# A change to a kernel

A Trainium2 kernel in Tile. Each change is traced through the code before it is run; then its result is given, and at the end why.

## The inputs

From the reference program:

~~~python
D_MODEL = 2048
BATCH = 1
SEQ = 256
DEPTH = 1
N_META = 16
HEAD_DIM = 64
RWKV_HEADS = 16
RWKV_WIDTH = RWKV_HEADS * HEAD_DIM
FOX_HEADS = 16
FOX_WIDTH = FOX_HEADS * HEAD_DIM
DECAY_LORA = 96
AAA_LORA = 96
GATE_LORA = 256
D_FF = -(-8 * D_MODEL // (3 * 256)) * 256
Q_BLOCK = 128
RMS_EPS = 1e-6
GN_EPS = 64e-5
ATTN_SCALE = HEAD_DIM ** -0.5
RWKV_SPLITS = (RWKV_WIDTH, 2 * RWKV_WIDTH, 3 * RWKV_WIDTH,
               3 * RWKV_WIDTH + DECAY_LORA, 3 * RWKV_WIDTH + DECAY_LORA + AAA_LORA)
RWKV_COLS = 3 * RWKV_WIDTH + DECAY_LORA + AAA_LORA + GATE_LORA
FOX_SPLITS = (FOX_WIDTH, 2 * FOX_WIDTH, 3 * FOX_WIDTH)
FOX_COLS = 3 * FOX_WIDTH + FOX_HEADS
N_IN = RWKV_COLS + FOX_COLS + 2 * D_MODEL
kernel_name = 'hybrid_rwkv7_fox_meta_gated_block'
F32 = jnp.float32
_drawn_inputs = setup_inputs
def setup_inputs(seed: int = 0) -> dict:
    key = jax.random.key(seed)
    ks = jax.random.split(key, 24)
    nrm = lambda k, shape, scale: jax.random.normal(k, shape, F32) * scale
    Dp = DEPTH
    return {
        'x': nrm(ks[0], (BATCH, SEQ, D_MODEL), 1.0),
        'meta_tokens': nrm(ks[1], (N_META, D_MODEL), 1.0),
        'norm1_g': 1.0 + nrm(ks[2], (Dp, D_MODEL), 0.05),
        'w_in': nrm(ks[3], (Dp, D_MODEL, N_IN), D_MODEL ** -0.5),
        'rwkv_mu': jax.random.uniform(ks[4], (Dp, RWKV_COLS), F32, 0.0, 1.0),
        'rwkv_w0': jax.random.uniform(ks[5], (Dp, RWKV_WIDTH), F32, -5.0, -1.0),
        'rwkv_w2': nrm(ks[6], (Dp, DECAY_LORA, RWKV_WIDTH), 0.5 * DECAY_LORA ** -0.5),
        'rwkv_a0': nrm(ks[7], (Dp, RWKV_WIDTH), 0.1),
        'rwkv_a2': nrm(ks[8], (Dp, AAA_LORA, RWKV_WIDTH), 0.5 * AAA_LORA ** -0.5),
        'rwkv_g2': nrm(ks[9], (Dp, GATE_LORA, RWKV_WIDTH), GATE_LORA ** -0.5),
        'rwkv_k_k': 0.85 + nrm(ks[10], (Dp, RWKV_WIDTH), 0.05),
        'rwkv_k_a': 1.0 + nrm(ks[11], (Dp, RWKV_WIDTH), 0.05),
        'rwkv_r_k': nrm(ks[12], (Dp, RWKV_HEADS, HEAD_DIM), 0.1),
        'rwkv_gn_w': 1.0 + nrm(ks[13], (Dp, RWKV_WIDTH), 0.05),
        'rwkv_gn_b': nrm(ks[14], (Dp, RWKV_WIDTH), 0.01),
        'fox_q_norm_g': 1.0 + nrm(ks[15], (Dp, HEAD_DIM), 0.05),
        'fox_k_norm_g': 1.0 + nrm(ks[16], (Dp, HEAD_DIM), 0.05),
        'fox_f_bias': jax.random.uniform(ks[17], (Dp, FOX_HEADS), F32, 1.0, 4.0),
        'w_branch_a': nrm(ks[18], (Dp, RWKV_WIDTH, D_MODEL), RWKV_WIDTH ** -0.5),
        'w_branch_b': nrm(ks[19], (Dp, FOX_WIDTH, D_MODEL), FOX_WIDTH ** -0.5),
        'w_o': nrm(ks[20], (Dp, D_MODEL, D_MODEL), D_MODEL ** -0.5),
        'norm2_g': 1.0 + nrm(ks[21], (Dp, D_MODEL), 0.05),
        'w_gate_up': nrm(ks[22], (Dp, D_MODEL, 2 * D_FF), D_MODEL ** -0.5),
        'w_down': nrm(ks[23], (Dp, D_FF, D_MODEL), D_FF ** -0.5),
    }
def setup_inputs(seed=0):
    import zlib
    import numpy as np
    out = dict(_drawn_inputs(seed))
    spreads = {}
    factors = {'rwkv_w2': 6.449,
     'rwkv_a0': 4.238,
     'rwkv_k_k': 21.54,
     'rwkv_k_a': 3.464,
     'rwkv_gn_w': 3.502,
     'rwkv_gn_b': 28.693,
     'fox_q_norm_g': 7.979,
     'fox_k_norm_g': 5.95}
    for name, (base, spread) in spreads.items():
        noise = np.random.default_rng([zlib.crc32(name.encode()), seed]).standard_normal(out[name].shape)
        drawn = base * np.exp(spread * noise) if base else spread * noise
        out[name] = __import__('jax').numpy.asarray(drawn.astype(out[name].dtype))
    for name, factor in factors.items():
        out[name] = (out[name] * factor).astype(out[name].dtype)
    return out
~~~

## The kernel

This version passes the check below. Parts that the changes do not touch are left out, as marked.

~~~python
import math
from contextlib import ExitStack
import concourse.bass as bass
import concourse.tile as tile
from concourse import mybir
from concourse._compat import with_exitstack
from concourse.masks import make_identity
F32 = mybir.dt.float32
F32R = mybir.dt.float32r
I32 = mybir.dt.int32
AF = mybir.ActivationFunctionType
ALU = mybir.AluOpType
AX = mybir.AxisListType
PSUM = bass.MemoryType.PSUM
DRAM = bass.MemoryType.DRAM
P = 128
D = 2048
NMETA = 16
T = 256
L = NMETA + T
HD = 64
MR = HD + NMETA
W = 1024
DFF = 5632
RMS_EPS = 1e-6
GN_EPS = 64e-5
KAPPA = math.exp(-0.5)
NEG = -1.0e30
R1, R2 = 0.703952253, 2.38924456
ROOT = 0.375 * R1
KT = D // P
C_FOX = 3520
C_FL = 6592
C_GATE = 6608
RAWB = 3
WB = 3
ZB = 6
MB = 4
EB = 8
GATEB = 3
PSM = 4
LANES = 112
BETWEEN = 2
MIX = 0.47
HOP = 3050
PREP = 5200
LANE = 24000
GAP = 250
LERP = 2800
BIAS = 7000
STEP = 1000
NORM = 4200
SUMS = 2000
X_RS = 1400
X_SPREAD = 1400
X_V = 1900
X_SC = 1600
X_EXP = 1100
X_DIV = 1750
X_PT = 1400
Y_SQ = 1400
Y_SPREAD = 3300
Y_KK = 2900
Y_DECAY = 1400
Y_AB = 4400
Y_MAT = 2900
Y_NEXT = 2300
Y_BONUS = 1200
Y_TRBK = 1400
Y_TRV = 1100
Y_TR0 = 1600
Y_RHS = 1400
Y_U = 1400
Y_XT = 1400
Y_QT = 1200
Y_GN = 1400
FORGET = 14000
@with_exitstack
def hybrid_block(ctx, tc, A, out, dbg=None):
    nc = tc.nc
    dbg = dbg or {}
    x = A["x"][0]
    meta = A["meta_tokens"]
    w_in = A["w_in"][0]
    def dump(name, ap):
        if name in dbg:
            nc.sync.dma_start(dbg[name], ap)
    cp = ctx.enter_context(tc.tile_pool(name="cp", bufs=1))
    wp = ctx.enter_context(tc.tile_pool(name="wp", bufs=1))
    psm = ctx.enter_context(tc.tile_pool(name="psm", bufs=PSM, space=PSUM))
    psa = ctx.enter_context(tc.tile_pool(name="psa", bufs=8 - PSM, space=PSUM))
    dp = ctx.enter_context(tc.tile_pool(name="dp", bufs=1, space=DRAM))
    def main_ps(name):
        return psm.tile([P, 512], F32, tag="main", name=name)
    def aux_ps(name):
        return psa.tile([P, 512], F32, tag="aux", name=name)
    ident = cp.tile([P, P], F32, tag="ident", name="ident")
    make_identity(nc, ident)
    bones = cp.tile([P, P], F32R, tag="bones", name="bones")
    bsum = cp.tile([P, 2], F32, tag="bsum", name="bsum")
    nc.gpsimd.memset(bsum, 0.0)
    mup = cp.tile([P, P], F32, tag="mup", name="mup")
    cmask = cp.tile([P, P], F32, tag="cmask", name="cmask")
# ... lines 104 to 106 left out
    for h in range(2):
        rows = slice(h * HD, (h + 1) * HD)
        nc.gpsimd.memset(bsum[rows, h:h + 1], 1.0)
        nc.gpsimd.memset(mup[rows, :], 1.0)
        for i, op in enumerate((ALU.is_gt, ALU.is_ge)):
            v = mup[rows, i * HD:(i + 1) * HD]
            nc.gpsimd.affine_select(out=v, in_=v, compare_op=op, fill=0.0, base=0,
                                    pattern=[[1, HD]], channel_multiplier=-1)
    for h in range(2):
        nc.gpsimd.tensor_copy(bones[:, h * HD:(h + 1) * HD], bsum[:, h:h + 1].to_broadcast([P, HD]))
    lunit = cp.tile([LANES, 11, 32], F32, tag="lunit", name="lunit")
    nc.gpsimd.memset(lunit, 0.0)
# ... lines 119 to 127 left out
    scanm = cp.tile([P, L], F32, tag="scanm", name="scanm")
    nc.gpsimd.memset(scanm, 1.0)
    nc.gpsimd.memset(scanm[:, 0:1], 0.0)
    nc.gpsimd.memset(scanm[:, NMETA:].rearrange("p (c t) -> p c t", t=HD)[:, :, 0:1], 0.0)
    ones = cp.tile([P, 1], F32, tag="ones", name="ones")
    nc.gpsimd.memset(ones, 1.0)
    xp_pool = tc.tile_pool(name="xp", bufs=1, reuse_waits="tile")
    xp = xp_pool.__enter__()
    xhl = xp.tile([P, KT, 2, L], F32R, tag="xhl", name="xhl")
    xh, xl = xhl[:, :, 0, :], xhl[:, :, 1, :]
    rsb = xp.tile([P, L], F32, tag="rsb", name="rsb")
    lo_pool = tc.tile_pool(name="lo", bufs=1, reuse_waits="tile")
    lo = lo_pool.__enter__()
    y_pool = tc.tile_pool(name="yp", bufs=1, side="right", reuse_waits="tile")
    yp = y_pool.__enter__()
    ya = yp.tile([P, 8, T], F32, tag="ya", name="ya")
    yb = yp.tile([P, 8, T], F32, tag="yb", name="yb")
    fx_pool = tc.tile_pool(name="fx", bufs=1, side="right", reuse_waits="tile")
    fx = fx_pool.__enter__()
    rw_pool = tc.tile_pool(name="rw", bufs=1, side="right", reuse_waits="tile")
    rw = rw_pool.__enter__()
    def et(name):
        return rw.tile([P, 2, L], F32, tag="e", name=name, bufs=EB)
    def ot(name):
        return rw.tile([P, 2, T], F32, tag="o", name=name, bufs=3)
    def mt(name):
        return rw.tile([P, 8, HD], F32, tag="m", name=name, bufs=MB)
    def st_(name):
        return rw.tile([P, 2, HD], F32, tag="s", name=name, bufs=6)
    def nkt(name):
        return rw.tile([P, 2, 8, 2 * HD], F32, tag="nk", name=name, bufs=1)
    def bst(tag, name):
        return rw.tile([P, 2, 8, HD], F32, tag=tag, name=name, bufs=1)
    def s2t(name):
        return rw.tile([P, 2, 2, HD], F32, tag="s2", name=name, bufs=4)
    def zt_(name):
        return rw.tile([P, 274], F32, tag="z", name=name, bufs=ZB)
    n1c = cp.tile([P, KT], F32, tag="n1c", name="n1c")
    n1r = s2t("n1r").rearrange("p a b c -> p (a b c)")[:KT, :P]
    nc.sync.dma_start(n1r, A["norm1_g"][0].rearrange("(r c) -> r c", c=P))
    x0 = nkt("x0").rearrange("p h i c -> p (h i c)")
    x1 = [bst(t, f"x1{t}").rearrange("p h i c -> p (h i c)") for t in ("bt", "sv")]
    xm = [et(f"xm{c}").rearrange("p m t -> p (m t)")[:NMETA, :512] for c in range(4)]
    xt = [(x0[:, c * 512:(c + 1) * 512], x1[c // 2][:, (c % 2) * 512:(c % 2 + 1) * 512], xm[c]) for c in range(4)]
    def xload(c):
        for t in range(2):
            nc.sync.dma_start(xt[c][t], x[t * P:(t + 1) * P, c * 512:(c + 1) * 512])
        nc.sync.dma_start(xt[c][2], meta[:, c * 512:(c + 1) * 512])
    xload(0)
    ss1 = cp.tile([P, 3, 4], F32, tag="ss1", name="ss1")
    rs1 = cp.tile([P, 3], F32, tag="rs1", name="rs1")
    ms1 = cp.tile([P, 3], F32, tag="ms1", name="ms1")
    eps1 = cp.tile([P, 3], F32, tag="eps1", name="eps1")
    nc.gpsimd.memset(ss1, 1.0)
    def xT(k):
        pt = aux_ps(f"xT{k}")
        c, cs = k // 4, slice((k % 4) * P, (k % 4 + 1) * P)
        nc.tensor.transpose(pt[:, 0:NMETA], xt[c][2][:, cs], ident[:NMETA, :NMETA])
        for t in range(2):
            nc.tensor.transpose(pt[:, NMETA + t * P:NMETA + (t + 1) * P], xt[c][t][:, cs], ident)
        nc.scalar.activation(xh[:, k, :], pt[:, :L], AF.Copy, scale=n1c[:, k:k + 1])
        nc.vector.scalar_tensor_tensor(xl[:, k, :], pt[:, :L], n1c[:, k:k + 1], xh[:, k, :].bitcast(F32),
                                       op0=ALU.mult, op1=ALU.subtract)
    def squares(c):
        junk = mt(f"junk{c}").rearrange("p i v -> p (i v)")
        for t in range(3):
            n = P if t < 2 else NMETA
            nc.scalar.activation(junk[:n], xt[c][t], AF.Square, accum_out=ss1[:n, t, c:c + 1])
    def rsqrt_steps(pool, y, x, shape, tag):
        t = pool.tile(shape, F32, tag=tag, name=tag)
        nc.vector.tensor_scalar(y.bitcast(I32), x.bitcast(I32), -0.5, 1595932665.0, op0=ALU.mult, op1=ALU.add)
        nc.vector.tensor_tensor(t, y, y, op=ALU.mult)
        nc.vector.scalar_tensor_tensor(t, x, -1.0, t, op0=ALU.mult, op1=ALU.mult)
        nc.vector.scalar_tensor_tensor(y, t, R2, y, op0=ALU.add, op1=ALU.mult)
        yield STEP
        nc.vector.tensor_tensor(t, y, y, op=ALU.mult)
        nc.vector.scalar_tensor_tensor(t, x, -R1 * R1, t, op0=ALU.mult, op1=ALU.mult)
        nc.vector.scalar_tensor_tensor(t, t, 10.0 / 3.0, t, op0=ALU.add, op1=ALU.mult)
        nc.vector.tensor_scalar(t, t, ROOT, 5.0 * ROOT, op0=ALU.mult, op1=ALU.add)
        nc.vector.tensor_tensor(y, t, y, op=ALU.mult)
        yield STEP
    def rsqrt_small(*args):
        for _ in rsqrt_steps(*args):
            pass
    def rstd1():
        nc.vector.tensor_reduce(ms1, ss1, axis=AX.X, op=ALU.add)
        nc.vector.tensor_scalar(ms1, ms1, 1.0 / D, RMS_EPS, op0=ALU.mult, op1=ALU.add)
        nc.vector.tensor_scalar(eps1, ms1, RMS_EPS, None, op0=ALU.mult)
        rsqrt_small(cp, rs1, ms1, [P, 3], "rst1")
        obs = []
        for t in range(3):
            ob = s2t(f"rb{t}").rearrange("p a b c -> p (a b c)")[:, :P]
            nc.vector.tensor_copy(ob, rs1[:, t:t + 1].to_broadcast([P, P]))
            obs.append(ob)
        def back():
            prb = aux_ps("prb1")[:, :L]
            nc.tensor.transpose(prb[:, 0:NMETA], obs[2][:NMETA], ident[:NMETA, :NMETA])
            for t in range(2):
                nc.tensor.transpose(prb[:, NMETA + t * P:NMETA + (t + 1) * P], obs[t], ident)
            nc.vector.tensor_copy(rsb, prb)
        return back
    vcol = cp.tile([P, P], F32, tag="vcol", name="vcol")
    vrow = s2t("vrow").rearrange("p a b c -> p (a b c)")[:, :P]
    nc.gpsimd.memset(vrow, 0.0)
    rowpos = {}
    nrow = [0]
    def vec_rows(name, ap, n):
        rowpos[name] = nrow[0]
        nc.gpsimd.dma_start(vrow[nrow[0]:nrow[0] + n, :], ap.rearrange("(r c) -> r c", c=P))
        nrow[0] += n
    def vec_part(name, pieces):
        r = nrow[0]
        rowpos[name] = r
        for c0, ap in pieces:
            nc.gpsimd.dma_start(vrow[r:r + 1, c0:c0 + ap.shape[0]], ap.rearrange("(o c) -> o c", o=1))
        nrow[0] += 1
    mu = A["rwkv_mu"][0]
# ... lines 245 to 258 left out
    qk8 = cp.tile([P, 1], F32, tag="qk8", name="qk8")
    def vc(name, i=0):
        c = rowpos[name] + i
        return vcol[:, c:c + 1]
    def columns():
        pv = aux_ps("pvec")
        nc.tensor.transpose(pv[:, :P], vrow, ident)
        nc.vector.tensor_copy(vcol, pv[:, :P])
        nc.vector.tensor_scalar(qk8, vc("q_g"), vc("k_g"), HD ** -0.5, op0=ALU.mult, op1=ALU.mult)
# ... lines 268 to 272 left out
    def wload(parts, n, between=None):
        raw = wp.tile([P, 1024], F32, tag="raw", name="raw", bufs=RAWB)
        wh = wp.tile([P, 1024], F32R, tag="wh", name="wh", bufs=WB)
        wl = wp.tile([P, 1024], F32R, tag="wl", name="wl", bufs=WB)
        res = []
        for prow, c0, shape, srcs in parts:
# ... lines 279 to 283 left out
            def v(t):
                return t[:prow, c0:c0 + size].rearrange(f"p ({names}) -> p {names}", **kw)
# ... lines 286 to 294 left out
    ALL = slice(None)
    def kblock(ap):
        return ap.rearrange("(k p) c -> p k c", p=P)
    def mm3(ps, wh, wl, ah, al, first, last):
        nc.tensor.matmul(ps, wh, ah, start=first, stop=False)
        nc.tensor.matmul(ps, wh, al, start=False, stop=False)
        nc.tensor.matmul(ps, wl, ah, start=False, stop=last)
    pending = []
    streams = []
    clock = [0.0, 0.0, 0.0]
    def spawn(gen, delay):
        streams.append([clock[0] + delay, gen])
    def stage(st):
        try:
            st[0] = clock[0] + (next(st[1]) or HOP)
        except StopIteration:
            streams.remove(st)
    def pe_mm(out_, lhsT, rhs, start, stop):
        clock[2] += 4 * max(lhsT.shape[-1], rhs.free_size()) / 2.4
        nc.tensor.matmul(out_, lhsT, rhs, start=start, stop=stop)
    def pe_tr(out_, in_, ident_):
        clock[2] += P / 2.4
        nc.tensor.transpose(out_, in_, ident_)
    def slot(ns):
        clock[0] += ns
        if clock[0] < clock[1]:
            return
        due = [st for st in streams if st[0] <= clock[0]]
        if due:
            clock[2] = 0.0
            stage(min(due, key=lambda st: st[0]))
            clock[1] = clock[0] + max(GAP, MIX * clock[2])
    def finish_job():
        if pending:
            pending.pop()()
    def run(jobs):
        for load, mul in jobs:
            w = load()
            finish_job()
            pending.append(lambda w=w, mul=mul: mul(w))
    def drain():
        finish_job()
        while streams:
            stage(min(streams, key=lambda st: st[0]))
    def mm2(ps, wh, wl, act, first, last):
        if last:
            nc.tensor.matmul(ps[:, :T], wl, act[:, 0, :], start=False, stop=False)
        nc.tensor.matmul(ps.rearrange("p (a t) -> p a t", a=2), wh, act, start=first, stop=last)
        if not last:
            nc.tensor.matmul(ps[:, :T], wl, act[:, 0, :], start=False, stop=False)
    def halves(dst, ps):
        nc.scalar.activation(dst, ps[:, :T], AF.Copy)
        nc.vector.tensor_tensor(dst, dst, ps[:, T:], op=ALU.add)
    def cm_jobs(wap, nk, act, n0, n, post, alloc=main_ps, name="cm", two=True):
        box = []
        cols = wap.shape[1]
        nm, kb = cols // P, 1024 // cols
        def mk(q):
            def load():
                return wload([(P, 0, [kb, cols], [((ALL,), kblock(wap[q * kb * P:(q + 1) * kb * P, :]))])], 1024)
            def mul(w):
                (wh, wl), = w
                if q == 0:
                    box.extend(alloc(f"{name}_{m}") for m in range(nm))
                for m in range(nm):
                    ms = slice(m * P, (m + 1) * P)
                    for k in range(kb):
                        kt = q * kb + k
                        a = act[:, kt, :, n0:n0 + n]
                        if n == T and two:
                            mm2(box[m], wh[:, k, ms], wl[:, k, ms], a, kt == 0, kt == nk - 1)
                        else:
                            mm3(box[m][:, :n], wh[:, k, ms], wl[:, k, ms], a[:, 0], a[:, 1], kt == 0, kt == nk - 1)
                        slot(3 * n / 2.4)
                if q == nk // kb - 1:
                    post(box)
            return load, mul
        return [mk(q) for q in range(nk // kb)]
    def lerp(ps, rows, mucol, dst, full, later=None):
# ... lines 374 to 386 left out
        def finish():
            nc.vector.scalar_tensor_tensor(dst, d[:rows, :n], mucol, cu, op0=ALU.mult, op1=ALU.add)
            if later is not None:
                later.append(1)
            return
            yield
        if later is None:
            next(finish(), None)
        else:
            spawn(finish(), LERP)
    def split(hi, lo_, src):
        nc.scalar.activation(hi, src, AF.Copy)
        nc.vector.tensor_tensor(lo_, src, hi.bitcast(F32), op=ALU.subtract)
    twh = lo.tile([96, L], F32R, tag="twh", name="twh")
    twl = lo.tile([96, L], F32R, tag="twl", name="twl")
    adh = lo.tile([96, L], F32R, tag="adh", name="adh")
    adl = lo.tile([96, L], F32R, tag="adl", name="adl")
    sgh = lo.tile([P, 2, T], F32R, tag="sgh", name="sgh")
    sgl = lo.tile([P, 2, T], F32R, tag="sgl", name="sgl")
    flr = slice(96, 112)
    fl = et("fl")[:, 0, :]
    ncd = dp.tile([16, L], F32, tag="ncd", name="ncd")
    cq = cp.tile([P, 2, 16], F32, tag="cq", name="cq")
    rsk = cp.tile([P, 3], F32, tag="rsk", name="rsk")
    gate_done = []
    def lora_jobs():
        box = []
        def first(i):
            for k in range(2):
                xT(2 * i + k)
        def mk(q):
            rs = slice(q * 256, (q + 1) * 256)
            def load():
                w = wload([(P, 0, [2, 208], [((ALL, ALL, slice(0, 192)), kblock(w_in[rs, 3072:3264])),
                                             ((ALL, ALL, slice(192, 208)), kblock(w_in[rs, C_FL:C_FL + 16]))]),
                           (P, 512, [2, 256], [((ALL,), kblock(w_in[rs, 3264:3520]))])], 1024,
                          between=first if q == 0 else None)
                if q < 3:
                    xload(q + 1)
                return w
# ... lines 427 to 451 left out
    def lora_post(pw, pa, pg0, pg1):
# ... lines 453 to 461 left out
        for i, pg in enumerate((pg0, pg1)):
            sg = zt_("sg")
            lerp(pg, P, vc("mu_g", i), sg[:, :T], False)
            nc.scalar.activation(sg[:, :T], sg[:, :T], AF.Sigmoid)
            split(sgh[:, i, :], sgl[:, i, :], sg[:, :T])
    def forget_gate():
        fa = zt_("fa")
        fc = et("fc")[:, 0, :]
        nc.scalar.activation(fa[flr, :L], fl[flr, :], AF.Abs)
        nc.scalar.activation(fa[flr, :L], fa[flr, :L], AF.Exp, scale=-1.0)
        nc.scalar.activation(fa[flr, :L], fa[flr, :L], AF.Ln, bias=1.0)
        nc.vector.scalar_tensor_tensor(fa[flr, :L], fl[flr, :], 0.0, fa[flr, :L], op0=ALU.min, op1=ALU.subtract)
        nc.vector.tensor_tensor_scan(fc[flr, :], ones[flr, 0:1].to_broadcast([16, L]),
                                     fa[flr, :L], 0.0, op0=ALU.mult, op1=ALU.add)
        dump("fc", fc[flr, :])
        nfc = zt_("nfc")
        nc.vector.tensor_scalar(nfc[flr, :L], fc[flr, :], -1.0, None, op0=ALU.mult)
        nc.sync.dma_start(ncd, nfc[flr, :L])
        yield 15000
        pcq = aux_ps("pcq")
        for t in range(2):
            pe_tr(pcq[:, t * 16:(t + 1) * 16], fc[flr, NMETA + t * P:NMETA + (t + 1) * P],
                                ident[flr, flr])
        nc.vector.tensor_copy(cq, pcq[:, :32].rearrange("p (t h) -> p t h", h=16))
        prk = aux_ps("prk")
        for t in range(2):
            pe_tr(prk[:, t * P:(t + 1) * P], rsb[:, t * P:(t + 1) * P], ident)
        pe_tr(prk[:NMETA, 2 * P:3 * P], rsb[:, T:L], ident)
        nc.vector.tensor_copy(rsk[:, 0:2], prk[:, 0:P + 1:P])
        nc.vector.tensor_copy(rsk[:NMETA, 2:3], prk[:NMETA, 2 * P:2 * P + 1])
        gate_done.append(1)
    def tiles(n):
        return [(n - T, P), (n - P, P)] + ([(0, NMETA)] if n > T else [])
    def head_sums(dst, sqs, n, name):
        ps = aux_ps(name)
        if n > T:
            nc.gpsimd.memset(dst, 1.0)
        for i, (t0, w) in enumerate(tiles(n)):
            for m in range(2):
                c = 4 * i + 2 * m
                pe_mm(ps[:w, c:c + 2], sqs[m][:, t0:t0 + w], bsum, start=True, stop=True)
        return [(dst[:w, 4 * i:4 * i + 4], ps[:w, 4 * i:4 * i + 4]) for i, (_, w) in enumerate(tiles(n))]
    def spread(rs, m, n, name):
        tl = tiles(n)
        ex = et(name).rearrange("p m t -> p (m t)")[:, :3 * P].rearrange("p (i c) -> p i c", c=P)
        nc.scalar.activation(ex[:, :len(tl), :].rearrange("p i (h d) -> p i h d", h=2),
                             rs.rearrange("p (i m h) -> p i m h", m=2, h=2)[:, :, m, :].unsqueeze(3).to_broadcast(
                                 [P, len(tl), 2, HD]), AF.Copy)
        def back():
            ps = aux_ps(name)[:, :n]
            for i, (t0, w) in enumerate(tl):
                pe_tr(ps[:, t0:t0 + w], ex[:w, i, :], ident[:w, :w])
            return ps
        return back
    def rwkv_jobs(g):
        c0 = g * 256
        box = {"done": []}
        for nm in ("k", "v", "r"):
            box[nm] = et(f"{nm}{g}")
        jobs = []
        def post(nm, off, full):
            def f(pss):
                for m in range(2):
                    mc = vc("mu", off // P + g * 2 + m)
                    dst = box[nm]
                    lerp(pss[m], P, mc, dst[:, m, :] if full else dst[:, m, :T], full, box["done"])
            return f
        for nm, off, full in (("k", 1024, True), ("v", 2048, True), ("r", 0, False)):
            n0, n = (0, L) if full else (14, T + 2)
            jobs += cm_jobs(w_in[:, off + c0:off + c0 + 256], KT, xhl, n0, n, post(nm, off, full), name=f"{nm}{g}")
        def load():
            cs_ = slice(c0, c0 + 256)
            return wload([(96, 0, [2, 256], [((ALL, 0), A["rwkv_w2"][0][:, cs_]), ((ALL, 1), A["rwkv_a2"][0][:, cs_])]),
                          (P, 512, [2, 256], [((ALL,), kblock(A["rwkv_g2"][0][:, cs_]))])], 1024)
        def mul(w):
            (uh, ul), (gh, gl) = w
            gg = box["gg"] = ot(f"gg{g}")
            for m in range(2):
                ms = slice(m * P, (m + 1) * P)
                ps = main_ps(f"g{g}{m}")[:, :T]
                for k in range(2):
                    mm3(ps, gh[:, k, ms], gl[:, k, ms], sgh[:, k, :], sgl[:, k, :], k == 0, k == 1)
                nc.vector.tensor_copy(gg[:, m, :], ps)
            for nm, i, dh, dl, bname in (("sig", 0, twh, twl, "w0"), ("aa", 1, adh, adl, "a0")):
                dst = box[nm] = et(f"{nm}{g}")
                for m in range(2):
                    ms = slice(m * P, (m + 1) * P)
                    ps = (aux_ps if i == 0 else main_ps)(f"{nm}{g}{m}")[:, :L]
                    mm3(ps, uh[:, i, ms], ul[:, i, ms], dh, dl, True, True)
                    nc.scalar.activation(dst[:, m, :], ps, AF.Sigmoid, bias=vc(bname, 2 * g + m))
            spawn(rwkv_bg(g, box), HOP)
        jobs.append((load, mul))
        return jobs
    def hb(h):
        return slice(h * HD, (h + 1) * HD)
    def tok(c):
        return slice(0, HD) if c < 0 else slice(NMETA + c * HD, NMETA + (c + 1) * HD)
    def bcast(ap, n):
        return ap.unsqueeze(1).to_broadcast([P, n, ap.shape[1]])
    def rwkv_bg(g, box):
        kr, vr, rr, sg_, ag, gg = (box[n] for n in ("k", "v", "r", "sig", "aa", "gg"))
        rr = rr[:, :, :T]
        vi = lambda n, m: vc(n, 2 * g + m)
        while len(box["done"]) < 6:
            yield GAP
        kf = et(f"kf{g}")
        sq = et(f"sq{g}")
        for m in range(2):
            nc.vector.tensor_scalar(kf[:, m, :], ag[:, m, :], 1.0, vi("k_a", m), op0=ALU.subtract, op1=ALU.mult)
        nc.vector.scalar_tensor_tensor(kf, kf, 1.0, kr, op0=ALU.add, op1=ALU.mult)
        kk = kr
        for m in range(2):
            nc.scalar.activation(kk[:, m, :], kr[:, m, :], AF.Copy, scale=vi("k_k", m))
        nc.scalar.activation(sq, kk, AF.Square)
        yield Y_SQ
        kn_ = rw.tile([P, 12], F32, tag="kn", name=f"kn{g}", bufs=2)
        kr_ = rw.tile([P, 12], F32, tag="kn", name=f"kr{g}", bufs=2)
        for d, ps in head_sums(kn_, [sq[:, m, :] for m in range(2)], L, f"ss{g}"):
            nc.vector.tensor_scalar(d, ps, 1e-24, None, op0=ALU.max)
        yield from rsqrt_steps(rw, kr_, kn_, [P, 12], "kt")
        backs = [spread(kr_, m, L, f"kx{g}{m}") for m in range(2)]
        yield Y_SPREAD
        for m in range(2):
            nc.vector.tensor_tensor(kk[:, m, :], kk[:, m, :], backs[m](), op=ALU.mult)
        yield Y_KK
        cs = et(f"cs{g}")
        for m in range(2):
            nc.vector.tensor_tensor_scan(cs[:, m, :], scanm, sg_[:, m, :], 0.0, op0=ALU.mult, op1=ALU.add)
        dd = et(f"dd{g}")
        ex = sg_
        nc.vector.tensor_tensor(ex, cs, sg_, op=ALU.subtract)
        nc.scalar.activation(ex, ex, AF.Exp, scale=-KAPPA)
        nc.scalar.activation(dd, cs, AF.Exp, scale=-KAPPA)
        nc.scalar.activation(cs, cs, AF.Exp, scale=KAPPA)
        di = cs
        yield Y_DECAY
        ar = rw.tile([P, 2, 2, L], F32, tag="ar", name=f"ar{g}", bufs=1)
        nc.vector.scalar_tensor_tensor(ar[:, 0], kk, -1.0, ex, op0=ALU.mult, op1=ALU.mult)
        nc.vector.tensor_tensor(kk, kk, ag, op=ALU.mult)
        bk = rw.tile([P, 2, 4, 2, HD], F32, tag="bk", name=f"bk{g}", bufs=1)
        bk0 = s2t(f"bk0{g}")
        nc.gpsimd.memset(bk0, 0.0)
        def scaled(i, src):
            body = lambda t: t[:, :, NMETA:].rearrange("p m (c t) -> p m c t", t=HD)
            nc.vector.tensor_tensor(bk[:, :, :, i, :], body(src), body(di), op=ALU.mult)
            nc.vector.tensor_tensor(bk0[:, :, i, 0:NMETA], src[:, :, 0:NMETA], di[:, :, 0:NMETA], op=ALU.mult)
        scaled(0, kk)
        nc.vector.tensor_tensor(ar[:, 1, :, NMETA:], rr, dd[:, :, NMETA:], op=ALU.mult)
        dc = rw.tile([P, 2, 4], F32, tag="dc", name=f"dc{g}", bufs=2)
        nc.gpsimd.tensor_copy(dc, dd[:, :, NMETA - 1:NMETA + 3 * HD:HD])
        sq = et(f"rk{g}")
        for m in range(2):
            nc.vector.scalar_tensor_tensor(sq[:, m, :T], rr[:, m, :], vi("r_k", m), kf[:, m, NMETA:],
                                           op0=ALU.mult, op1=ALU.mult)
        scaled(1, kf)
        parts = [et(f"{n}{g}").bitcast(F32R)[:, :, :T] for n in ("rkh", "rkl")]
        split(*parts, sq[:, :, :T])
        yield Y_AB
        NK = nkt(f"NK{g}")
        NK0 = s2t(f"NK0{g}")
        nc.gpsimd.memset(NK0, 0.0)
        for m in range(2):
            pss = [aux_ps(f"mat{g}{m}{h}") for h in range(2)]
            for c in range(4):
                for h in range(2):
# ... lines 627 to 632 left out
        pss = [aux_ps(f"mat0{g}{h}") for h in range(2)]
# ... lines 634 to 641 left out
        d1 = dp.tile([36, 32, 32], F32, tag="d1", name=f"d1{g}", bufs=2)
        d2 = dp.tile([32, 33, 32], F32, tag="d2", name=f"d2{g}", bufs=2)
        d3 = dp.tile([4, 16, 32], F32, tag="d3", name=f"d3{g}", bufs=2)
        ln = rw.tile([LANES, 32, 32], F32, tag="ln", name=f"ln{g}", bufs=1)
# ... lines 646 to 656 left out
        N12 = rw.tile([P, 8, 32], F32, tag="n12", name=f"N12{g}", bufs=1)
# ... lines 658 to 673 left out
        BK, SV = (bst(t, f"{t}{g}") for t in ("bt", "sv"))
# ... lines 675 to 684 left out
        ps = aux_ps(f"trv{g}")
# ... lines 686 to 693 left out
        ps = aux_ps(f"tr0{g}")
# ... lines 695 to 702 left out
        lx = rw.tile([LANES, 11, 32], F32, tag="lx", name=f"lx{g}", bufs=1)
# ... lines 704 to 729 left out
        def step(c, S, BK, SV, NK, X, Y):
# ... lines 731 to 739 left out
            R = st_(f"R{g}{c}")
# ... lines 741 to 774 left out
        S = [None]
        SVm = SV
        meta_steps = step(-1, S, BK0, SV0, NK0, X0, None)
        XT = rw.tile([P, 8, 32], F32, tag="xt", name=f"XT{g}", bufs=1)
        QT = rw.tile([P, 8, 32], F32, tag="qt", name=f"QT{g}", bufs=1)
# ... lines 780 to 782 left out
        ps = aux_ps(f"QT{g}")
# ... lines 784 to 791 left out
        ps = aux_ps(f"X12{g}")
# ... lines 793 to 798 left out
        Y = mt(f"Y{g}")
        for c in range(4):
            yield from step(c, S, BK, SV, NK, X, Y)
        s1 = rw.tile([P, 8], F32, tag="g8", name=f"s1{g}", bufs=4)
        s2 = rw.tile([P, 8], F32, tag="g8", name=f"s2{g}", bufs=4)
        nc.vector.tensor_reduce(s1, Y, axis=AX.X, op=ALU.add)
        nc.vector.tensor_scalar(s1, s1, 1.0 / HD, None, op0=ALU.mult)
        nc.vector.tensor_tensor(Y, Y, s1.unsqueeze(2).to_broadcast([P, 8, HD]), op=ALU.subtract)
        ysq = mt(f"ysq{g}")
        nc.scalar.activation(ysq, Y, AF.Square)
        yield Y_GN
        nc.vector.tensor_reduce(s2, ysq, axis=AX.X, op=ALU.add)
        nc.vector.tensor_scalar(s1, s2, 1.0 / HD, GN_EPS, op0=ALU.mult, op1=ALU.add)
        yield from rsqrt_steps(rw, s2, s1, [P, 8], "gt")
        nc.vector.tensor_tensor(Y, Y, s2.unsqueeze(2).to_broadcast([P, 8, HD]), op=ALU.mult)
        yield NORM
        ps = aux_ps(f"yT{g}")
        for i in range(4):
            pe_tr(ps[:, i * P:(i + 1) * P], Y[:, 2 * i:2 * i + 2, :].rearrange("p i v -> p (i v)"), ident)
        yg = ya[:, 2 * g:2 * g + 2, :]
        for cc in range(2):
            for h in range(2):
                dst = yg[hb(h)].rearrange("p m (e f t) -> p m e f t", f=2, t=HD)[:, :, :, cc, :]
                src = ps[hb(cc), :].rearrange("p (m e h t) -> p m e h t", m=2, e=2, h=2)[:, :, :, h, :]
                if h == cc:
                    nc.scalar.activation(dst, src, AF.Copy)
                else:
                    nc.vector.tensor_copy(dst, src)
        for m in range(2):
            nc.vector.scalar_tensor_tensor(yg[:, m, :], yg[:, m, :], vi("gn_w", m), bo[:, m, :],
                                           op0=ALU.mult, op1=ALU.add)
        nc.vector.tensor_tensor(yg, yg, gg, op=ALU.mult)
        yield
    def fox_jobs(g):
        c0 = C_FOX + g * 256
        qn = fx.tile([P, 2, T], F32, tag="qn", name=f"qn{g}", bufs=2)
        kn = fx.tile([P, 2, L], F32, tag="kn", name=f"kn{g}", bufs=2)
        vv = fx.tile([P, 2, L], F32, tag="vv", name=f"vv{g}", bufs=1)
        jobs = []
        ready = []
        hs = fx.tile([P, 20], F32, tag="hs", name=f"hs{g}", bufs=4)
        hr = fx.tile([P, 20], F32, tag="hs", name=f"hr{g}", bufs=4)
        done = []
        def sums(sqs, dst, n):
            c = slice(0, 8) if dst is qn else slice(8, 20)
            for i, (d, ps) in enumerate(head_sums(hs[:, c], sqs, n, f"fss{g}{n}")):
                nc.vector.tensor_scalar(d, ps, 1.0 / HD, eps1[:d.shape[0], i:i + 1], op0=ALU.mult, op1=ALU.add)
            done.append(1)
            return
            yield
        def norms():
            while len(done) < 2:
                yield
            yield from rsqrt_steps(fx, hr, hs, [P, 20], "ht")
            yield X_RS
            nc.vector.tensor_tensor(hs[:, 0:8], hs[:, 0:8], hr[:, 0:8], op=ALU.mult)
            backs = [spread(hr[:, 8:20], m, L, f"fx{g}{m}") for m in range(2)]
            yield X_SPREAD
            for m in range(2):
                nc.vector.tensor_tensor(kn[:, m, :], kn[:, m, :], backs[m](), op=ALU.mult)
            yield
            ready.append(1)
        def post(dst, n):
            def f(pss):
                sqs = []
                for m in range(2):
                    ps = pss[m]
                    if dst is vv:
                        nc.scalar.activation(dst[:, m, :], ps[:, :n], AF.Copy)
                        continue
                    sq = fx.tile([P, L], F32, tag="sqf", name=f"sqf{g}", bufs=3)
                    if dst is qn:
                        halves(dst[:, m, :], ps)
                        nc.scalar.activation(sq[:, :n], dst[:, m, :], AF.Square)
                    else:
                        nc.scalar.activation(sq[:, :n], ps[:, :n], AF.Square)
                        nc.scalar.activation(dst[:, m, :], ps[:, :n], AF.Copy, scale=qk8)
                    sqs.append(sq)
                if dst is vv:
                    spawn(fox_bg(g, qn, kn, vv, hs, hr, ready), HOP)
                else:
                    spawn(sums(sqs, dst, n), SUMS)
                    if dst is kn:
                        spawn(norms(), PREP)
            return f
        for off, dst, n0, n in ((0, qn, NMETA, T), (1024, kn, 0, L), (2048, vv, 0, L)):
            jobs += cm_jobs(w_in[:, off + c0:off + c0 + 256], KT, xhl, n0, n, post(dst, n), name=f"f{off}{g}")
        return jobs
    def fox_bg(g, qn, kn, vv, hs, hr, ready):
        vt = fx.tile([P, 2, 256], F32, tag="vt", name=f"vt{g}", bufs=1)
        vm = fx.tile([NMETA, 256], F32, tag="vm", name=f"vm{g}", bufs=1)
        pv_ = aux_ps(f"pv{g}")
        pvm = aux_ps(f"pvm{g}")
        for m in range(2):
            ms = slice(m * P, (m + 1) * P)
            pe_tr(pvm[:NMETA, ms], vv[:, m, T:L], ident)
            for t in range(2):
                pe_tr(pv_[:, t * 256 + m * P:t * 256 + (m + 1) * P], vv[:, m, t * P:(t + 1) * P], ident)
        for t in range(2):
            nc.scalar.activation(vt[:, t, :], pv_[:, t * 256:(t + 1) * 256], AF.Copy, scale=rsk[:, t:t + 1])
        nc.vector.tensor_scalar(vm, pvm[:NMETA, :256], rsk[:NMETA, 2:3], None, op0=ALU.mult)
        yield
        while not ready or not gate_done:
            yield X_V
        qc = lambda t, m, h: slice(4 * t + 2 * m + h, 4 * t + 2 * m + h + 1)
        d0 = slice(NMETA, NMETA + P)
        d1 = slice(NMETA + P, L)
        cmb = cmask.unsqueeze(1).to_broadcast([P, 2, P])
        for m in range(2):
            bias = fx.tile([P, 2, L], F32, tag="bias", name=f"bias{g}{m}", bufs=1)
            b1 = fx.tile([P, 2, NMETA + P], F32, tag="b1", name=f"b1{g}{m}", bufs=1)
            h0 = 4 * g + 2 * m
            nc.sync.dma_start(bias, ncd[h0:h0 + 2, :].unsqueeze(0).to_broadcast([P, 2, L]))
            for h in range(2):
                for t, b_ in enumerate((b1[:, h, :], bias[:, h, :])):
                    nc.gpsimd.tensor_scalar(b_, bias[:, h, :NMETA + (t + 1) * P], cq[:, t, h0 + h:h0 + h + 1],
                                            hs[:, qc(t, m, h)], op0=ALU.add, op1=ALU.mult)
            nc.gpsimd.tensor_tensor(b1[:, :, d0], b1[:, :, d0], cmb, op=ALU.add)
            nc.gpsimd.tensor_tensor(bias[:, :, d1], bias[:, :, d1], cmb, op=ALU.add)
            yield BIAS
            sums = fx.tile([P, 4], F32, tag="sums", name=f"sums{g}{m}", bufs=2)
            ss = {}
            for t in range(2):
                n = NMETA + (t + 1) * P
                pss = [aux_ps(f"sc{g}{m}{h}{t}")[:, :n] for h in range(2)]
                for h in range(2):
                    pe_mm(pss[h], qn[hb(h), m, t * P:(t + 1) * P], kn[hb(h), m, :n], start=True, stop=True)
                for h in range(2):
                    s = fx.tile([P, L], F32, tag="s", name=f"s{g}{m}{h}{t}", bufs=4)
                    nm = fx.tile([P, 1], F32, tag="nm", name=f"nm{g}{m}{h}{t}", bufs=4)
                    bb = b1[:, h, :] if t == 0 else bias[:, h, :]
                    nc.vector.tensor_tensor_reduce(s[:, :n], pss[h], bb, 1.0, -3.0e38, op0=ALU.add, op1=ALU.max,
                                                   accum_out=nm)
                    r = hr[:, qc(t, m, h)]
                    nc.vector.tensor_scalar(nm, nm, -1.0, r, op0=ALU.mult, op1=ALU.mult)
                    nc.scalar.activation(s[:, :n], s[:, :n], AF.Exp, scale=r, bias=nm,
                                         accum_out=sums[:, 2 * t + h:2 * t + h + 1])
                    ss[h, t] = s
                yield X_SC
            yield X_EXP
            nc.vector.reciprocal(sums, sums)
            for t in range(2):
                for h in range(2):
# ... lines 942 to 946 left out
            for h in range(2):
# ... lines 948 to 953 left out
                pT = fx.tile([P, 3 * P], F32, tag="pT", name=f"pT{g}{m}{h}", bufs=2)
                nc.scalar.activation(pT, ppt[:, :3 * P], AF.Copy)
                pts.append(pT)
            pM = fx.tile([NMETA, P], F32, tag="pM", name=f"pM{g}{m}", bufs=1)
# ... lines 958 to 970 left out
    with tc.manual_schedule(engines={nc.scalar.engine}):
        warm = cp.tile([P, 1], F32, tag="warm", name="warm")
# ... lines 973 to 978 left out
    zgd = dp.tile([8, P, 2, 2, T], F32, tag="zgd", name="zgd")
    def gate_tile(j):
        if j not in gates:
            gates[j] = gt.tile([P, 2, 2, T], F32, tag="gate", name=f"gate{j}", bufs=GATEB)
        return gates[j]
    def gate_jobs():
        j, b = todo.pop(0)
        def post(pss):
            for m in range(2):
                if gt is None:
                    z = zt_("zg")[:, :T]
                    halves(z, pss[m])
                    nc.scalar.dma_start(zgd[j, :, b, m, :], z)
                    spilled.add((j, b))
                else:
                    halves(gate_tile(j)[:, b, m, :], pss[m])
# ... lines 995 to 1008 left out
    gt_pool = tc.tile_pool(name="gt", bufs=1, reuse_waits="tile")
    gt = gt_pool.__enter__()
    ys_pool = tc.tile_pool(name="ys", bufs=1, side="right", reuse_waits="tile")
    ys = ys_pool.__enter__()
    yas = ys.tile([P, 8, 2, T], F32R, tag="yas", name="yas")
    ybs = ys.tile([P, 8, 2, T], F32R, tag="ybs", name="ybs")
    mg_pool = tc.tile_pool(name="mg", bufs=1, side="right", reuse_waits="tile")
    mgp = mg_pool.__enter__()
    mgh = mgp.tile([P, KT, T], F32R, tag="mgh", name="mgh")
    mgl = mgp.tile([P, KT, T], F32R, tag="mgl", name="mgl")
    def split_group(g):
        for dst, src in ((yas, ya), (ybs, yb)):
            gs = slice(2 * g, 2 * g + 2)
            split(dst[:, gs, 0], dst[:, gs, 1], src[:, gs])
    def branch_jobs(j):
        tl = gate_tile(j)
# ... lines 1025 to 1028 left out
        def post(b):
            def f(pss):
                if b == 0:
                    tf = tl.rearrange("p b m t -> p (b m) t")
                    nc.vector.tensor_tensor(tf, tf, bcast(rsb[:, NMETA:], 4), op=ALU.mult)
                    nc.scalar.activation(tl, tl, AF.Sigmoid)
                for m in range(2):
                    nc.vector.tensor_tensor(tl[:, b, m, :], pss[m][:, :T], tl[:, b, m, :], op=ALU.mult)
                if b == 1:
                    nc.vector.tensor_tensor(tl[:, 0], tl[:, 0], tl[:, 1], op=ALU.add)
                    split(mgh[:, 2 * j:2 * j + 2, :], mgl[:, 2 * j:2 * j + 2, :], tl[:, 0])
            return f
# ... lines 1041 to 1055 left out
    hp_pool = tc.tile_pool(name="hp", bufs=1, reuse_waits="tile")
    hp = hp_pool.__enter__()
    hh = hp.tile([P, 2, D], F32, tag="hh", name="hh")
    hts = hp.tile([P, KT, 2, T], F32R, tag="hts", name="hts")
    ss2 = hp.tile([P, 2, 4], F32, tag="ss2", name="ss2")
    rs2 = hp.tile([P, 2], F32, tag="rs2", name="rs2")
    rsb2 = hp.tile([P, T], F32, tag="rsb2", name="rsb2")
# ... lines 1063 to 1065 left out
            def load():
                return wload([(P, 0, [2, 512], [((ALL,), kblock(wap[q * 256:(q + 1) * 256, :]))])], 1024)
# ... lines 1068 to 1083 left out
    for j in range(4):
        js = slice(j * 512, (j + 1) * 512)
        nc.sync.dma_start(hh[:, :, js], x[:, js].rearrange("(t p) c -> p t c", p=P))
        def post(t, ps, j=j, js=js):
            nc.vector.tensor_tensor(hh[:, t, js], ps, hh[:, t, js], op=ALU.add)
            jk = hp.tile([P, 512], F32, tag="jk", name=f"jk{j}{t}", bufs=2)
            nc.scalar.activation(jk, hh[:, t, js], AF.Square, accum_out=ss2[:, t, j:j + 1])
            if t == 0:
                return
            for k in range(4 * j, 4 * j + 4):
                pt = aux_ps(f"hT{k}")[:, :T]
                for t in range(2):
                    nc.tensor.transpose(pt[:, t * P:(t + 1) * P], hh[:, t, k * P:(k + 1) * P], ident)
                tmp = hp.tile([P, T], F32, tag="htmp", name=f"htmp{k}", bufs=3)
                nc.vector.tensor_scalar(tmp, pt, vc("n2", k), None, op0=ALU.mult)
                split(hts[:, k, 0, :], hts[:, k, 1, :], tmp)
# ... lines 1100 to 1102 left out
    ms2 = hp.tile([P, 2], F32, tag="ms2", name="ms2")
# ... lines 1104 to 1106 left out
    for t in range(2):
        ob = hp.tile([P, P], F32, tag="ob", name=f"ob{t}", bufs=2)
# ... lines 1109 to 1115 left out
    ap_pool = tc.tile_pool(name="ap", bufs=1, side="right", reuse_waits="tile")
    acp = ap_pool.__enter__()
    NF = DFF // P
    ach = acp.tile([P, NF, T], F32R, tag="ach", name="ach")
    acl = acp.tile([P, NF, T], F32R, tag="acl", name="acl")
    wgu = A["w_gate_up"][0]
    for j in range(DFF // 512):
        gs = [hp.tile([P, T], F32, tag="ga", name=f"ga{j}{m}", bufs=8) for m in range(4)]
        def post_gate(pss, gs=gs):
            for g, ps in zip(gs, pss):
                halves(g, ps)
                nc.vector.tensor_tensor(g, g, rsb2, op=ALU.mult)
                nc.scalar.activation(g, g, AF.Silu)
        def post_up(pss, gs=gs, j=j):
            for m, (g, ps) in enumerate(zip(gs, pss)):
                ub = hp.tile([P, T], F32, tag="ub", name=f"ub{j}{m}", bufs=2)
                halves(ub, ps)
                nc.vector.tensor_tensor(ub, ub, rsb2, op=ALU.mult)
                nc.vector.tensor_tensor(ub, ub, g, op=ALU.mult)
                split(ach[:, 4 * j + m, :], acl[:, 4 * j + m, :], ub)
# ... lines 1136 to 1140 left out
        def post(t, ps, js=js):
            nc.vector.tensor_tensor(hh[:, t, js], ps, hh[:, t, js], op=ALU.add)
            nc.sync.dma_start(out[0][t * P:(t + 1) * P, js], hh[:, t, js])
# ... lines 1144 to 1147 left out
_INS = ['x', 'meta_tokens', 'norm1_g', 'w_in', 'rwkv_mu', 'rwkv_w0', 'rwkv_w2', 'rwkv_a0', 'rwkv_a2',
        'rwkv_g2', 'rwkv_k_k', 'rwkv_k_a', 'rwkv_r_k', 'rwkv_gn_w', 'rwkv_gn_b', 'fox_q_norm_g',
        'fox_k_norm_g', 'fox_f_bias', 'w_branch_a', 'w_branch_b', 'w_o', 'norm2_g', 'w_gate_up', 'w_down']
def kernel(**inputs):
# ... lines 1152 to 1158 left out
    for name in _INS:
        a = _np.ascontiguousarray(inputs[name])
        arrays[f"in_{name}_dram"] = a
        aps[name] = nc.dram_tensor(f"in_{name}_dram", a.shape, _mybir.dt.from_np(a.dtype), kind="ExternalInput").ap()
    out = nc.dram_tensor("out_0_dram", (1, T, D), _mybir.dt.float32, kind="ExternalOutput").ap()
# ... lines 1164 to 1168 left out
~~~

## The check

Each version is built for the chip and then run in the instruction-level simulator with its race detector on. The run must end, and the outputs must be finite and agree with the reference within bounds. A version can fail by a data race, a semaphore race, a deadlock, NaN or inf, wrong values, a read of memory that it has not written, or a refusal by the build. The simulator fills memory that was never written with NaN and refuses most reads of bytes that still belong to an earlier tile. Tile gives a tile its slot at its first write; tiles of one tag take their slots in the order in which the code first writes them, while other ready work may be reordered; a deadlock over slots is found when the kernel is built.

## Change 1, to the kernel above

~~~diff
--- before.py
+++ after.py
@@ -52,14 +52,14 @@
 NORM = 4200
 SUMS = 2000
 X_RS = 1400
-X_SPREAD = 1400
 X_V = 1900
 X_SC = 1600
 X_EXP = 1100
 X_DIV = 1750
 X_PT = 1400
 Y_SQ = 1400
-Y_SPREAD = 3300
+WRITTEN = 4000
+READ = 5000
 Y_KK = 2900
 Y_DECAY = 1400
 Y_AB = 4400
@@ -501,18 +501,20 @@
                 c = 4 * i + 2 * m
                 pe_mm(ps[:w, c:c + 2], sqs[m][:, t0:t0 + w], bsum, start=True, stop=True)
         return [(dst[:w, 4 * i:4 * i + 4], ps[:w, 4 * i:4 * i + 4]) for i, (_, w) in enumerate(tiles(n))]
-    def spread(rs, m, n, name):
-        tl = tiles(n)
-        ex = et(name).rearrange("p m t -> p (m t)")[:, :3 * P].rearrange("p (i c) -> p i c", c=P)
-        nc.scalar.activation(ex[:, :len(tl), :].rearrange("p i (h d) -> p i h d", h=2),
-                             rs.rearrange("p (i m h) -> p i m h", m=2, h=2)[:, :, m, :].unsqueeze(3).to_broadcast(
-                                 [P, len(tl), 2, HD]), AF.Copy)
-        def back():
-            ps = aux_ps(name)[:, :n]
-            for i, (t0, w) in enumerate(tl):
-                pe_tr(ps[:, t0:t0 + w], ex[:w, i, :], ident[:w, :w])
-            return ps
-        return back
+    def spread(pool, rs, c0, name):
+        rt = pool.tile([P, 32], F32, tag="rt", name=f"rt{name}", bufs=1)
+        nc.vector.transpose(rt, rs)
+        fd = dp.tile([4, L], F32, tag="fd", name=f"fd{name}", bufs=2)
+        for i, (t0, w) in enumerate(tiles(L)):
+            for b in range(-(-w // 32)):
+                c, n = 32 * b + c0 + 4 * i, min(w, 32)
+                nc.sync.dma_start(fd[:, t0 + 32 * b:t0 + 32 * b + n], rt[c:c + 4, :n])
+        yield WRITTEN
+        ex = et(name)
+        for h in range(2):
+            nc.sync.dma_start(ex[h * HD:(h + 1) * HD], fd[h::2].unsqueeze(0).to_broadcast([HD, 2, L]))
+        yield READ
+        return ex
     def rwkv_jobs(g):
         c0 = g * 256
         box = {"done": []}
@@ -574,15 +576,14 @@
             nc.scalar.activation(kk[:, m, :], kr[:, m, :], AF.Copy, scale=vi("k_k", m))
         nc.scalar.activation(sq, kk, AF.Square)
         yield Y_SQ
-        kn_ = rw.tile([P, 12], F32, tag="kn", name=f"kn{g}", bufs=2)
-        kr_ = rw.tile([P, 12], F32, tag="kn", name=f"kr{g}", bufs=2)
+        kn_ = rw.tile([P, 12], F32, tag="kn", name=f"kn{g}", bufs=1)
+        kr_ = rw.tile([P, 32], F32, tag="kr", name=f"kr{g}", bufs=1)
+        nc.gpsimd.memset(kr_, 0.0)
         for d, ps in head_sums(kn_, [sq[:, m, :] for m in range(2)], L, f"ss{g}"):
             nc.vector.tensor_scalar(d, ps, 1e-24, None, op0=ALU.max)
-        yield from rsqrt_steps(rw, kr_, kn_, [P, 12], "kt")
-        backs = [spread(kr_, m, L, f"kx{g}{m}") for m in range(2)]
-        yield Y_SPREAD
-        for m in range(2):
-            nc.vector.tensor_tensor(kk[:, m, :], kk[:, m, :], backs[m](), op=ALU.mult)
+        yield from rsqrt_steps(rw, kr_[:, :12], kn_, [P, 12], "kt")
+        ex = yield from spread(rw, kr_, 0, f"kx{g}")
+        nc.vector.tensor_tensor(kk, kk, ex, op=ALU.mult)
         yield Y_KK
         cs = et(f"cs{g}")
         for m in range(2):
@@ -836,8 +837,9 @@
         vv = fx.tile([P, 2, L], F32, tag="vv", name=f"vv{g}", bufs=1)
         jobs = []
         ready = []
-        hs = fx.tile([P, 20], F32, tag="hs", name=f"hs{g}", bufs=4)
-        hr = fx.tile([P, 20], F32, tag="hs", name=f"hr{g}", bufs=4)
+        hs = fx.tile([P, 20], F32, tag="hs", name=f"hs{g}", bufs=2)
+        hr = fx.tile([P, 32], F32, tag="hr", name=f"hr{g}", bufs=2)
+        nc.gpsimd.memset(hr, 0.0)
         done = []
         def sums(sqs, dst, n):
             c = slice(0, 8) if dst is qn else slice(8, 20)
@@ -849,13 +851,11 @@
         def norms():
             while len(done) < 2:
                 yield
-            yield from rsqrt_steps(fx, hr, hs, [P, 20], "ht")
+            yield from rsqrt_steps(fx, hr[:, :20], hs, [P, 20], "ht")
             yield X_RS
             nc.vector.tensor_tensor(hs[:, 0:8], hs[:, 0:8], hr[:, 0:8], op=ALU.mult)
-            backs = [spread(hr[:, 8:20], m, L, f"fx{g}{m}") for m in range(2)]
-            yield X_SPREAD
-            for m in range(2):
-                nc.vector.tensor_tensor(kn[:, m, :], kn[:, m, :], backs[m](), op=ALU.mult)
+            ex = yield from spread(fx, hr, 8, f"fx{g}")
+            nc.vector.tensor_tensor(kn, kn, ex, op=ALU.mult)
             yield
             ready.append(1)
         def post(dst, n):
~~~

### Trace

1. The hunks in order.
 - Constants: `X_SPREAD` and `Y_SPREAD` go; `WRITTEN = 4000` and `READ = 5000` arrive.
 - `spread` is now a generator. It touches a new tag `rt` ([P, 32], bufs=1, in the caller's pool), a new DRAM tag `fd` ([4, L], bufs=2 in `dp`), one `e` tile in place of two, and no aux PSUM.
 - `rwkv_bg`: tag `kn` has bufs=1, new tag `kr` is [P, 32] with bufs=1, with a memset, and one multiply over [P, 2, L].
 - `fox_jobs`: `hs` has bufs=2, new tag `hr` is [P, 32] with bufs=2, with a memset at the call.
 - `norms`: `hr[:, :20]`, then `spread(fx, hr, 8, ...)`, then one multiply.

2. Constants. The printed users of `X_SPREAD` and `Y_SPREAD` were the two removed yields. `X_RS`, `Y_KK` and `Y_SQ` stay defined. The delays only steer trace order; Tile adds the waits.

3. What does `nc.vector.transpose(rt, rs)` write? Both sides are [128, 32] fp32 in SBUF. The Trainium skill, in its VectorE page, says the engine transposes independent 32×32 blocks. So rt[32b + c, n] = rs[32b + n, c] for b = 0..3. Input and output both start in partition 0, and there is one input. All 128×32 elements of `rt` are written.

4. Is every element of `rs` written before this read? For rwkv, `nc.gpsimd.memset(kr_, 0.0)` covers 32 columns and `rsqrt_steps(rw, kr_[:, :12], ...)` then rewrites columns 0..11. Its input `kn_` is filled by the memset to 1.0 in `head_sums` (n = 272 > 256) and then by sums for the named rows. For fox, `hs[:, 8:20]` gets that memset. `hs[:, 0:8]` comes from n = 256, whose two tiles have w = 128, so every row is written. `while len(done) < 2` places both before the rsqrt. `hr` columns 20..31 are zeros. No NaN enters the transpose.

5. Do the indices into `fd` agree? `tiles(272)` is (16, 128), (144, 128), (0, 16).
 - First trip, i=0, b=0, c0=0: c = 0, n = 32; rt[0:4, 0:32] goes to fd[:, 16:48]. Row j holds column j = 2m+h for tokens 16..47, as `c = 4 * i + 2 * m` in `head_sums` lays them.
 - Middle, i=1, b=2: c = 68; rt[68:72, :32] goes to fd[:, 208:240]. Partition 68 is block 2, column 4, and the tokens are 144+64 onward. They match.
 - Last, i=2: ceil(16/32) = 1 trip, c = 8, n = 16; rt[8:12, :16] goes to fd[:, 0:16].
 - Fox, c0=8: c runs to 96+8+4 = 108 for i=1, b=3, and to 16 for i=2, so columns 8..19 are read. The highest row is 111.
 The writes cover 16..143, 144..271 and 0..15: all 272 columns of all four rows, each once.

6. Reading back: `fd[h::2]` takes rows h and h+2, meaning m=0 and m=1 for head h. With `unsqueeze(0).to_broadcast([HD, 2, L])` the source is [64, 2, 272], and the destination `ex[h*64:(h+1)*64]` has the same shape. h=0 fills partitions 0..63 and h=1 fills 64..127, the same head split as `bsum`. The source repeats, the destination does not. The SBUF side takes its partitions from dim 0. Every byte of `ex` is written before the multiply.

7. Can the second DMA read `fd` early? The DMA page of the Trainium skill warns that a queue does not order a read after an earlier write; only the full completion semaphore does. `fd` is a Tile DRAM tile, so its nine writers and two readers are tracked accesses and get that wait, as does the `ex` multiply. `WRITTEN` is not what protects the data.

8. Operands: the fp32 DMAs cast nothing and touch no PSUM. Starting partitions such as 68 belong to DMA operands, not engine ones. `nc.vector.tensor_tensor(kk, kk, ex, op=ALU.mult)` has two [128, 2, 272] SBUF inputs from partition 0, so no quadrant mismatch. `kn` and `ex` in `norms` are the same. The sliced `kr_[:, :12].bitcast(I32)` keeps its 4-byte size. The GpSimd memsets are on SBUF.

9. Slots of the small tags. `kn` and `kr` formerly shared two slots, now one each: `kr_` of g+1 waits for the transpose of g, which needs only `rt`. `rt` of g+1 waits for nine DMAs out of `rt` of g. The two reads of `fd` need an `e` slot. The chain goes from `kr` to `rt` and ends there, and the question moves to `e`.

10. Live `e` tiles in `rwkv_bg`: k, v, r, sig, aa, kf is six, plus `ex` makes seven (`sq` ends at the head sums). The old code had eight here. After `cs` and `dd`, with `ex` released, the count is eight, equal to EB. Suppose a fox `ex` is first written at the `Y_DECAY` yield. It waits for sig. The next rwkv stage's `ar[:, 0]` product is the last read of sig and needs no new `e` tile, so the slot comes free. The fox multiply then frees it, and the later `rk`, `rkh`, `rkl` find slots from sig, aa and k. No cycle. A fox caller now needs one slot, not two.

11. The rwkv chain takes 9000 instead of 3300 at this point. Could k, v, r of g+1 crowd it? From spawn to the last `e` tiles is roughly 3050+1400+2000+9000+2900+1400, near 20 µs on the trace clock. One 16-block projection of 272 tokens takes 32 × 340 ns, about 10.9 µs; a fox group between would put the next k beyond 43 µs. The job order is in left-out lines, so this margin is not certain. Even with k landing earlier, step 10's releases need no later tile.

12. The memset of `hr` runs when `fox_jobs(g)` is called, before any sum. If several groups are built in advance, `hr` of g=2 waits for the last reader of g=0, the `nm` and Exp operands in `fox_bg`. Tag order is 0, 1, 2, 3, and other ready GpSimd work may pass the waiting memset. Nothing of group 0 needs `hr` of group 2, so the wait ends.

13. `norms` now signals about 7.6 µs later. `fox_bg` tests `while not ready or not gate_done`, and `drain` runs all streams, so the delay loses nothing. `qn` and `kn` keep two slots. In `norms`, `hs[:, 0:8]` is scaled before the spread; only columns 8..19 of `hr` are shipped, and `hr` is unmodified for the later `r` reads.

14. Space: `rw` and `fx` each grow by 192 bytes per partition. The total cannot be formed. PSUM use falls, since two aux tiles per call vanish.

15. Weighing: layout, coverage and initialisation all hold by hand. The riskiest new access is the broadcast read of `fd` after nine small writes, closed by `fd` being a tracked tile from `dp.tile([4, L], ...)`. The remaining doubt is a slot cycle on `e` or `hr` through the unseen job order. The forecast is a pass.

Verdict before the run: it passes the check (chance of passing: 77 in 100).

### Result

The version passed the check. It also gave the right result on a Trainium2 chip.

## Why change 1 passed

A near version deadlocked:

~~~text
DeadlockException: Deadlock detected!
Tile lx1_3390 (needed by I-3396, InstTensorCopy from kernel.py::717) is waiting for a slot of tag 'lx' of pool 'rw' (bufs=1); all of that tag's slots are held by lx0_1729.
Tile bias01_2096 (needed by I-2098, InstDMACopy from kernel.py::910) is waiting for a slot of tag 'bias' of pool 'fx' (bufs=1); all of that tag's slots are held by bias00_1784.
Tile qlss0_1192 (needed by I-1194, InstTensorTensor from kernel.py::403) is waiting for a slot of tag 'e' of pool 'rw' (bufs=8); all of that tag's slots are held by aa0_1124, k0_591, kf0_1173, qhss0_1191, r0_593, sig0_1113, sq0_1174, v0_592.
[cut]
~~~

From that version to this one (the hunks that bear on the fault; 6 others are left out):

~~~diff
--- before.py
+++ after.py
@@ -506,28 +502,18 @@
                 pe_mm(ps[:w, c:c + 2], sqs[m][:, t0:t0 + w], bsum, start=True, stop=True)
         return [(dst[:w, 4 * i:4 * i + 4], ps[:w, 4 * i:4 * i + 4]) for i, (_, w) in enumerate(tiles(n))]
-    def norm_steps(sq, floor, dst, name):
-        hi, lo_ = (et(f"{n}{name}").bitcast(F32R) for n in ("qh", "ql"))
-        split(hi, lo_, sq)
-        yield STEP
-        pss = []
-        for m in range(2):
-            ps = aux_ps(f"{name}{m}")[:, :L]
-            for i, part in enumerate((hi, lo_)):
-                clock[2] += L / 2.4
-                nc.tensor.matmul(ps, bones, part[:, m, :], start=i == 0, stop=i == 1)
-            pss.append(ps)
-        x = sq
-        for m in range(2):
-            floor(x[:, m, :], pss[m])
-        yield STEP
-        y, z = et(f"ny{name}"), et(f"nz{name}")
-        nc.scalar.activation(z, x, AF.Ln)
-        nc.scalar.activation(y, z, AF.Exp, scale=-0.5)
-        nc.scalar.activation(z, y, AF.Square)
-        yield 2 * STEP
-        nc.vector.tensor_tensor(z, x, z, op=ALU.mult)
-        nc.vector.scalar_tensor_tensor(z, z, -10.0 / 3.0, z, op0=ALU.add, op1=ALU.mult)
-        nc.vector.scalar_tensor_tensor(y, z, 5.0, y, op0=ALU.add, op1=ALU.mult)
-        nc.vector.scalar_tensor_tensor(dst, y, 0.375, dst, op0=ALU.mult, op1=ALU.mult)
+    def spread(pool, rs, c0, name):
+        rt = pool.tile([P, 32], F32, tag="rt", name=f"rt{name}", bufs=1)
+        nc.vector.transpose(rt, rs)
+        fd = dp.tile([4, L], F32, tag="fd", name=f"fd{name}", bufs=2)
+        for i, (t0, w) in enumerate(tiles(L)):
+            for b in range(-(-w // 32)):
+                c, n = 32 * b + c0 + 4 * i, min(w, 32)
+                nc.sync.dma_start(fd[:, t0 + 32 * b:t0 + 32 * b + n], rt[c:c + 4, :n])
+        yield WRITTEN
+        ex = et(name)
+        for h in range(2):
+            nc.sync.dma_start(ex[h * HD:(h + 1) * HD], fd[h::2].unsqueeze(0).to_broadcast([HD, 2, L]))
+        yield READ
+        return ex
     def rwkv_jobs(g):
         c0 = g * 256
@@ -591,6 +577,12 @@
         nc.scalar.activation(sq, kk, AF.Square)
         yield Y_SQ
-        yield from norm_steps(sq, lambda x_, ps: nc.vector.tensor_scalar(x_, ps, 1e-24, None, op0=ALU.max),
-                              kk, f"ss{g}")
+        kn_ = rw.tile([P, 12], F32, tag="kn", name=f"kn{g}", bufs=1)
+        kr_ = rw.tile([P, 32], F32, tag="kr", name=f"kr{g}", bufs=1)
+        nc.gpsimd.memset(kr_, 0.0)
+        for d, ps in head_sums(kn_, [sq[:, m, :] for m in range(2)], L, f"ss{g}"):
+            nc.vector.tensor_scalar(d, ps, 1e-24, None, op0=ALU.max)
+        yield from rsqrt_steps(rw, kr_[:, :12], kn_, [P, 12], "kt")
+        ex = yield from spread(rw, kr_, 0, f"kx{g}")
+        nc.vector.tensor_tensor(kk, kk, ex, op=ALU.mult)
         yield Y_KK
         cs = et(f"cs{g}")
~~~

The tightest resource is tag `e` of pool `rw`, eight slots. When `rwkv_bg` normalises k, it holds k, v, r, sig, aa, kf and `sq`, which makes seven. All but `sq` are still needed afterwards. In this version `sq` is last read by the matmuls in `head_sums`. `spread` then takes a single tile, `ex = et(name)`, so the count stays at seven until `nc.vector.tensor_tensor(kk, kk, ex, op=ALU.mult)` releases it. `cs` and `dd` later bring the count to eight, the limit.

The near version shows what the small [P, 12] sums and the single `ex` prevent. Its `norm_steps` took `qh` and `ql` together and then `split(hi, lo_, sq)`. With `sq` still to be read by the subtraction, `qh` was the eighth tile and `ql` the ninth. The message lists exactly aa0, k0, kf0, qhss0, r0, sig0, sq0 and v0 as holders. I-1194, an InstTensorTensor, waits for qlss0. None of the eight can be released before that instruction. The waits on `lx` and `bias` are likely other streams stopped behind it.

The limit is in the code and message, `EB = 8`, and a slot frees only after its tile's last access, read or write. The `fd` round trip is ordered because `fd` is a Tile tile. The DMA page of the Trainium skill requires the completion wait, which Tile generates.

The trace in hindsight. The forecast was right. Step 10 decided it: six long-lived `e` tiles plus `ex` is seven, and `cs` and `dd` make eight, equal to `EB`. It is incomplete: it did not count the earlier seven with `sq`, the place where the near version reached nine, and it left out `fl` and `fc`, which also use tag `e`. Steps 3 to 6 recount correctly: nine writes covering all 272 columns, highest partition 111.

Steps 11 and 12 rested on a job order that lies in left-out lines. The result settles their doubt about slot cycles on `e` and `hr` for this schedule, and the chip run gave the right result with the transpose and the `fd` round trip.

To carry over. When a normalisation inside a stream changes its temporaries, count the live tiles of the shared tag at each first write, including a source still to be read, and compare the peak with `bufs`.
